# A change to a kernel

A Trainium2 kernel in Tile. Each change is traced through the code before it is run; then its result is given, and at the end why.

## The inputs

From the reference program:

~~~python
D_MODEL = 1024
BATCH = 1
SEQ = 512
DEPTH = 2
GRID_W = 64
CTX_LEN = 256
Q_BLOCK = 128
ROPE_BASE = 10000.0
LN_EPS = 1e-5
RMS_EPS = 1e-6
MLA_HEADS = 8
MLA_Q_RANK = 256
MLA_KV_RANK = 128
MLA_NOPE_DIM = 64
MLA_ROPE_DIM = 32
MLA_V_DIM = 64
MLA_SCALE = (MLA_NOPE_DIM + MLA_ROPE_DIM) ** -0.5
HG_HEADS = 4
HG_KEY_DIM = 128
HG_VAL_DIM = 128
HG_CHUNK = 64
HG_SCALE = HG_KEY_DIM ** -0.5
DIFF_HEADS = 4
DIFF_HEAD_DIM = 64
DIFF_V_DIM = 2 * DIFF_HEAD_DIM
DIFF_SCALE = DIFF_HEAD_DIM ** -0.5
BRANCH_WIDTH = 512
N_BRANCHES = 3
FF_HIDDEN = -(-8 * D_MODEL // (3 * 256)) * 256
DEEPNORM_ALPHA = (2 * DEPTH) ** 0.25
DEEPNORM_BETA = (8 * DEPTH) ** -0.25
IN_SPLITS = (
    MLA_Q_RANK, MLA_KV_RANK, MLA_ROPE_DIM,
    HG_HEADS * HG_KEY_DIM, HG_HEADS * HG_KEY_DIM,
    HG_HEADS * HG_KEY_DIM, HG_HEADS * HG_VAL_DIM,
    HG_HEADS * HG_VAL_DIM,
    DIFF_HEADS * 2 * DIFF_HEAD_DIM, DIFF_HEADS * 2 * DIFF_HEAD_DIM, DIFF_HEADS * DIFF_V_DIM,
)
~~~

The reference program's inputs, by name, type and shape:

~~~text
x: float32 [1, 512, 1024]
c: float32 [1, 1024]
ctx: float32 [1, 256, 1024]
c_ctx: float32 [1024]
w_mod: float32 [2, 1024, 6144]
b_mod: float32 [2, 6144]
w_in: float32 [2, 1024, 4512]
mla_q_norm: float32 [2, 256]
mla_kv_norm: float32 [2, 128]
w_uq: float32 [2, 256, 768]
w_ukv: float32 [2, 128, 1024]
hg_lb_logits: float32 [2, 2, 512]
hg_norm: float32 [2, 128]
diff_lambda: float32 [2, 4, 64]
diff_subln: float32 [2, 128]
w_branch: float32 [2, 3, 512, 1024]
w_gate: float32 [2, 3, 1024, 1024]
b_gate: float32 [2, 3, 1024]
w_o: float32 [2, 1024, 1024]
ln1_g: float32 [2, 1024]
ln1_b: float32 [2, 1024]
w_ff1: float32 [2, 1024, 5632]
w_ff2: float32 [2, 2816, 1024]
ln2_g: float32 [2, 1024]
ln2_b: float32 [2, 1024]
~~~

## The kernel

This version passes the check below. Parts that the changes do not touch are left out, as marked.

~~~python
import math
from contextlib import ExitStack
import numpy as np
import concourse.bass as bass
import concourse.tile as tile
from concourse import mybir
from concourse._compat import with_exitstack
F32 = mybir.dt.float32
F32R = mybir.dt.float32r
U8 = mybir.dt.uint8
AF = mybir.ActivationFunctionType
ALU = mybir.AluOpType
AX = mybir.AxisListType
P = 128
D = 1024
NK = 8
TX, TC, T = 512, 256, 768
XO = TC
DEPTH = 2
# ... lines 20 to 30 left out
XT = [2, 3, 4, 5]
CT = [0, 1]
def mmcost(n):
    return max(n, 250) * 0.000422
def rope_tables(rot):
    rows, gw = TX // 64, 64
# ... lines 37 to 41 left out
def const_arrays():
# ... lines 43 to 48 left out
        same = (i[:, None] // (2 * b)) == (i[None, :] // (2 * b))
# ... lines 50 to 67 left out
    rk = np.zeros((P, 4, 2, 32), np.float32)
# ... lines 69 to 75 left out
    sel = np.zeros((5, 2), np.float32)
    for j in range(2):
        sel[j, j] = sel[2 + j, j] = sel[4, j] = 1.0
    out["k_sel"] = sel
    cv = np.zeros((P, 8), np.float32)
# ... lines 81 to 86 left out
        self.clock, self.eng = clock, eng
# ... lines 88 to 92 left out
class Clock:
    def __init__(self, nc):
        self.nc = nc
        self.at = dict(tensor=0.0, vector=0.0, scalar=0.0, gpsimd=0.0, sync=0.0, dma=0.0)
# ... lines 97 to 107 left out
    def spans(ap):
        dims = [list(d) for d in ap.ap]
        pitch = dims[0][0]
        lo = ap.offset % pitch if pitch > 0 else ap.offset
# ... lines 112 to 120 left out
    def over(self, log, ap, eng=None):
# ... lines 122 to 129 left out
    def ready(self, *aps):
        return max(self.over(self.wrote, ap) for ap in aps)
# ... lines 132 to 135 left out
    def next(self, key, bufs):
        r = self.rings.get(key, ())
        return self.whole(r[-bufs]) if len(r) >= bufs else 0.0
# ... lines 139 to 143 left out
    def note(self, eng, op, a, k):
# ... lines 145 to 147 left out
        n = sizes[0] if eng == "tensor" else max(sizes[:3])
        start = self.at[eng]
        for x in ins:
            start = max(start, self.over(self.wrote, x, eng if eng == "tensor" else None))
# ... lines 152 to 154 left out
        start = max(start, self.over(self.used, outs[0], eng))
        if op == "dma_start":
            self.at[eng] = start + (0.53 if eng == "sync" else 1.1)
            self.at["dma"] = max(self.at["dma"], start + 0.6) + outs[0].size() * 4 / 360e3
            end = self.at["dma"] + 1.4
        else:
            if eng == "tensor":
                slow = op == "transpose" or n < 250 or ins[0].dtype == F32
                c, lat = max(n * (0.00084 if slow else 0.000422), 0.03) * (2 if ins[0].dtype == F32 and op != "transpose" and n < 250 else 1), 0.2
            elif eng == "vector":
                c, lat = 0.065 + n * (0.00052 if op == "tensor_copy" else 0.00065 if op == "tensor_scalar" else 0.00105), 0.15
            elif eng == "scalar":
# ... lines 167 to 170 left out
            self.at[eng] = start + c
            end = start + c + lat
        for o in outs:
            self.mark(self.wrote, o, end, eng)
        for x in ins + outs:
            self.mark(self.used, x, end, eng)
class At:
    def __init__(self, t):
        self.t = t
class Need:
    def __init__(self, tok):
        self.tok = tok
class Job:
    def __init__(self, body, load=None, n=0, eng="vector", cost=0.0):
        self.body, self.load, self.n, self.eng, self.cost = body, load, n, eng, cost
# ... lines 186 to 191 stand in the diff
        self.nc = self.ck = Clock(tc.nc)
        self.cnt = 0
        self.done = set()
        ec = ctx.enter_context
        self.cp = ec(tc.tile_pool(name="const", bufs=1))
        self.wp = ec(tc.tile_pool(name="wp", bufs=2, reuse_waits="tile"))
        self.hp = ec(tc.tile_pool(name="hp", bufs=2, reuse_waits="tile"))
        self.sp = ec(tc.tile_pool(name="sp", bufs=22, reuse_waits="tile"))
        self.smp = ec(tc.tile_pool(name="smp", bufs=16, reuse_waits="tile"))
        self.pp = ec(tc.tile_pool(name="pp", bufs=2, space=bass.MemoryType.PSUM, reuse_waits="tile"))
        self.dp = ec(tc.tile_pool(name="dp", bufs=1, space=bass.MemoryType.DRAM))
        self.kp = self.fp = None
        self.kctx = self.fctx = None
        self.jobs, self.side, self.every, self.tick = [], [], 0, 0
        self.jpos = 0
        self.cur = None
        self.wjobs = []
# ... lines 209 to 215 stand in the diff
        self.cnt += 1
        return f"{s}{self.cnt}"
    def slab(self, dt=F32):
        return self.sp.tile([P, T], dt, tag="s", name=self.nm("s"))
    def k6(self, shape, dt=F32):
        return self.ck.ring("k", 8, self.kp.tile(shape, dt, tag="k", name=self.nm("k")))
    def sm(self, n):
        return self.smp.tile([P, n], F32, tag=f"sm{n}", bufs=12 if n <= 2 else 3, name=self.nm("sm"))
    def bank(self):
        return self.ck.ring("b", 4, self.pp.tile([P, 512], F32, tag="b", bufs=4, name=self.nm("b")))
    def sbank(self):
        return self.ck.ring("S", 2, self.pp.tile([P, 1024], F32, tag="S", bufs=2, name=self.nm("S")))
    def dram(self, shape):
        return self.dp.tile(shape, F32, name=self.nm("d"))
    def ln4(self):
        return self.fp.tile([P, D], F32, tag="ln", bufs=6, name=self.nm("ln"))
    def openF(self):
        self.fctx = ExitStack()
        self.fp = self.fctx.enter_context(self.tc.tile_pool(name=self.nm("F"), bufs=4, reuse_waits="tile"))
    def closeF(self):
        self.fctx.close()
        self.fp = None
    def openM(self):
        self.kctx = ExitStack()
        self.kp = self.kctx.enter_context(self.tc.tile_pool(name=self.nm("M"), bufs=8, reuse_waits="tile"))
# ... lines 241 to 243 left out
    def add(self, job):
        if self.side and job.load is not None and self.every:
            self.tick += 1
            while self.tick >= self.every and self.side:
                self.tick -= self.every
                j = self.side.pop(0)
                self._add(j)
                while self.side and self.side[0].load is None:
                    self._add(self.side.pop(0))
        self._add(job)
    def _add(self, job):
        self.jobs.append(job)
        if job.load is not None:
            job.widx = len(self.wjobs)
            self.wjobs.append(job)
    def flush_side(self):
        while self.side:
            self._add(self.side.pop(0))
# ... lines 262 to 268 stand in the diff
            elif self.rawout[0] < 3:
                pool, j.rk, tag, bufs = self.wp, 0, "wr", 3
            elif j.late and self.fp is not None and self.rawout[1] < 1:
                pool, j.rk, tag, bufs = self.fp, 1, "wrf", 1
            else:
                return
            self.rawout[j.rk] += 1
            j.raw = self.ck.ring(tag, bufs, pool.tile([P, D], F32, tag=tag, bufs=bufs, name=self.nm("wr")))
            j.load(j.raw)
            self.wload += 1
    def split_w(self, hi, lo, raw, eng=None):
        nc = self.nc
        nc.scalar.copy(hi, raw)
        (eng or nc.vector).tensor_tensor(lo, raw, hi.bitcast(F32), ALU.subtract)
    def do_conv(self, upto):
        self.pump()
# ... lines 285 to 292 stand in the diff
            j.hi = self.ck.ring("wh", 3, self.wp.tile([P, D], F32R, tag="wh", bufs=3, name=self.nm("wh")))
            j.lo = self.ck.ring("wl", 3, self.wp.tile([P, D], F32R, tag="wl", bufs=3, name=self.nm("wl")))
            self.split_w(j.hi[:, :j.n], j.lo[:, :j.n], j.raw[:, :j.n], getattr(self.nc, j.eng))
            self.rawout[j.rk] -= 1
            self.wconv += 1
            self.pump()
    def ahead(self, i, n):
        while n and i + 1 < len(self.wjobs):
            i += 1
            n -= self.wjobs[i].conv is None
        return i + 1
    def dstep(self):
        if self.cur is None:
# ... lines 306 to 309 left out
            if job.load is not None:
                self.do_conv(self.ahead(job.widx, 1))
            self.cur = (job, job.body(job), [0], [None], self.jpos - 1)
            self.spent = 0.0
        job, gen, n, need, _ = self.cur
        if need[0] is not None:
            if need[0] not in self.done:
# ... lines 317 to 319 left out
        if self.modq and self.ck.ready(self.modq[0][0]()) <= self.ck.at["tensor"]:
            self.modq.pop(0)[1]()
        if job.load is not None and n[0] == 2 and not job.defer:
            self.do_conv(self.ahead(job.widx, 2))
        try:
            r = next(gen)
# ... lines 326 to 328 left out
        if isinstance(r, Need):
            if r.tok not in self.done:
# ... lines 331 to 335 left out
    def until(self, tok):
        while tok not in self.done:
            c = self.dstep()
            assert c is not None, (tok, self.cur and self.cur[3])
    def weave(self, lgen):
        owed = 0.0
        for r in lgen:
            if isinstance(r, Need):
                self.until(r.tok)
                owed = min(owed, 0.0)
                continue
            if isinstance(r, At):
                while self.ck.at["tensor"] < r.t - 0.1 and self.dstep() is not None:
                    pass
                continue
            owed += r
            while owed > 0.3:
                c = self.dstep()
                if c is None:
                    owed = 0.0
                    break
                owed -= c
    def drain(self):
        while self.jpos < len(self.jobs) or self.cur is not None:
            c = self.dstep()
            assert c is not None, self.cur[3]
    def split(self, hi, lo, src, lo_eng=None):
        nc = self.nc
        nc.scalar.copy(hi, src)
        (lo_eng or nc.vector).tensor_tensor(lo, src, hi.bitcast(F32), ALU.subtract)
# ... lines 366 to 370 left out
    def fm_body(self, nk, rhs, groups, evac, m=P, wofs=0, needs=None):
        def body(job):
            hi = job.hi[:].rearrange("p (k n) -> p k n", k=NK)
            lo = job.lo[:].rearrange("p (k n) -> p k n", k=NK)
            yield from self.fm_groups(lambda k: (hi[:, wofs + k, :m], lo[:, wofs + k, :m]), nk, rhs, groups, evac, m, needs)
        return body
    def fm_groups(self, wt, nk, rhs, groups, evac, m=P, needs=None):
        for gi, (o, n) in enumerate(groups):
            if needs:
                yield Need(needs[gi])
            ps = self.bank()
# ... lines 382 to 387 left out
            evac(ps, o, n)
            yield (6 if nk % 2 == 0 else 3) * mmcost(n)
    def hrhs(self, h):
        hi, lo = h
        return lambda k, o, n: (hi[:, k, o:o + n], lo[:, k, o:o + n])
    def load_fm(self, w, kt):
        def load(raw):
            n = w.shape[1]
            self.nc.sync.dma_start(
                raw[:].rearrange("p (k n) -> p k n", k=NK)[:, :kt, :n], w.rearrange("(k p) n -> p k n", p=P))
        return load
    def setup(self):
# ... lines 400 to 452 stand in the diff
        mv = self.mask[:].rearrange("p a b -> p (a b)")
        for a, b in ((0, 512), (512, NLEV * P)):
            mf = self.slab()
            nc.sync.dma_start(mf[:, :b - a], I["k_mask"][:, a:b])
            nc.vector.tensor_copy(mv[:, a:b], mf[:, :b - a])
        self.rm = cp.tile([P, TX], F32, name="rm")
        nc.sync.dma_start(self.rm[:], I["k_rope_m"])
        self.rk = cp.tile([P, 4, 2, 32], F32, name="rk")
        nc.sync.dma_start(self.rk[:].rearrange("p a b c -> p (a b c)"), I["k_rope_k"])
        cv = self.colv[0]
        lg = cv[:, 29:45].rearrange("p (a d n) -> p a d n", a=2, d=2)
        l0, l1 = lg[:, :, 0], lg[:, :, 1]
        def t8(s):
            return cp.tile([P, 2, 4], F32, name=s)
# ... lines 467 to 481 left out
        for l in range(DEPTH):
            li = 0.8 - 0.6 * math.exp(-0.3 * l)
            dl = self.slab()
            nc.gpsimd.dma_start(dl[:, :256], I["diff_lambda"][l:l + 1].rearrange("o a b -> o (a b)").to_broadcast([P, 256]))
            dv = dl[:, :256].rearrange("p (a b c) -> p a b c", a=2, b=2)
            pr = dl[:, 256:384].rearrange("p (a c) -> p a c", a=2)
            nc.vector.tensor_tensor(pr, dv[:, :, 0], dv[:, :, 1], ALU.mult)
            s2 = self.sm(2)
            nc.vector.tensor_reduce(s2[:], pr, AX.X, ALU.add)
            nc.scalar.activation(s2[:], s2[:], AF.Exp)
            nl = cp.tile([P, 1], F32, name=f"nlam{l}")
            nc.vector.tensor_sub(nl[:], s2[:, 1:2], s2[:, 0:1])
            nc.vector.tensor_scalar(nl[:], nl[:], -li, None, ALU.add)
            self.nlam.append(nl)
# ... lines 496 to 502 stand in the diff
        def post(mr):
            p2 = self.bank()
            if sec in (2, 5):
                nc.tensor.matmul(p2[:2, :], self.sel[:], mr[:5, :512], start=True, stop=True)
                gs = self.slab()
                nc.scalar.copy(gs[:2, :512], p2[:2, :])
                nc.sync.dma_start(self.grow[l][:, 0 if sec == 2 else 1, half * 512:(half + 1) * 512], gs[:2, :512])
            else:
                for q in range(4):
                    nc.tensor.transpose(p2[:, q * 8:q * 8 + 5], mr[:5, q * P:(q + 1) * P], self.ident[:5, :5])
                tv = self.sm(32)
                nc.vector.tensor_copy(tv[:].rearrange("p (q e) -> p q e", q=4)[:, :, :5],
                                      p2[:, :32].rearrange("p (q e) -> p q e", q=4)[:, :, :5])
                t4 = tv[:].rearrange("p (q e) -> p q e", q=4)
                si = {0: 0, 1: 1, 3: 2, 4: 3}[sec]
                dst = self.mc[l][:, si, half * 4:half * 4 + 4, :]
                nc.vector.tensor_tensor(dst, t4[:, :, 0:2], t4[:, :, 2:4], ALU.add)
                nc.vector.tensor_tensor(dst, dst, t4[:, :, 4:5].to_broadcast([P, 4, 2]), ALU.add)
                if si in (1, 3):
                    nc.vector.tensor_scalar(dst, dst, 1.0, None, ALU.add)
            self.done.add(f"mod{l}_{blk}")
        def mk(u):
            w = I["w_mod"][l][u * 256:(u + 1) * 256, blk * 512:(blk + 1) * 512]
            def load(raw):
                nc.sync.dma_start(raw[:].rearrange("p (k n) -> p k n", k=2), w.rearrange("(k p) n -> p k n", p=P))
            def body(job):
                if u == 0:
                    st["ps"] = self.bank()
                    st["mr"] = self.slab()
# ... lines 532 to 549 stand in the diff
        st = {}
        sec, half = blk // 2, blk % 2
        def fin():
            if sec in (2, 5):
                st["gs"] = gs = self.bc()
                nc.sync.dma_start(gs[:2, 512:], I["b_mod"][l:l + 1, blk * 512:(blk + 1) * 512].to_broadcast([2, 512]))
            hi, lo = (self.fp.tile([P, D], F32R, tag="ln", bufs=6, name=self.nm("ln")) for _ in range(2))
            acc = st["acc"]
            self.split(hi[:], lo[:], acc[:])
            st["hl"] = hi, lo
        def post():
            hi, lo = st["hl"]
            ps = self.bank()
            for j, (v, w) in enumerate(((0, hi), (1, hi), (0, lo), (1, lo))):
                nc.tensor.matmul(ps[:2, :], self.e2[:, v, :], w[:, v * 512:(v + 1) * 512], start=(j == 0), stop=(j == 3))
            if sec in (2, 5):
                gs = st["gs"]
                nc.vector.tensor_tensor(gs[:2, :512], ps[:2, :], gs[:2, 512:], ALU.add)
                nc.sync.dma_start(self.grow[l][:, 0 if sec == 2 else 1, half * 512:(half + 1) * 512], gs[:2, :512])
                self.done.add(f"mod{l}_{blk}")
            else:
                st["gs"] = gs = self.bc()
                nc.scalar.copy(gs[:2, :512], ps[:2, :])
        def post2():
            gs = st["gs"]
            p2 = self.bank()
            for q in range(4):
                nc.tensor.transpose(p2[:, q * 2:q * 2 + 2], gs[:2, q * P:(q + 1) * P], self.ident[:2, :2])
            si = {0: 0, 1: 1, 3: 2, 4: 3}[sec]
            dst = self.mc[l][:, si, half * 4:half * 4 + 4, :]
            nc.vector.tensor_tensor(dst, p2[:, :8].rearrange("p (q e) -> p q e", q=4),
                                    self.bmT[l][:, blk * 4:blk * 4 + 4].unsqueeze(2).to_broadcast([P, 4, 2]), ALU.add)
            if si in (1, 3):
                nc.vector.tensor_scalar(dst, dst, 1.0, None, ALU.add)
            self.done.add(f"mod{l}_{blk}")
        def mk(u):
            w = I["w_mod"][l][u * 256:(u + 1) * 256, blk * 512:(blk + 1) * 512]
            def load(raw):
                nc.sync.dma_start(raw[:].rearrange("p (k n) -> p k n", k=2), w.rearrange("(k p) n -> p k n", p=P))
            def conv(job):
                if u == 0:
                    st["acc"] = self.ln4()
                acc = st["acc"]
                for k2 in range(2):
                    rv = job.raw[:, k2 * 512:(k2 + 1) * 512]
                    c0, c1 = (self.cact[:, v * 8 + 2 * u + k2:v * 8 + 2 * u + k2 + 1] for v in range(2))
                    a0, a1 = acc[:, :512], acc[:, 512:]
                    if u == 0 and k2 == 0:
                        nc.vector.tensor_scalar(a0, rv, c0, None, ALU.mult)
                        nc.scalar.activation(a1, rv, AF.Identity, scale=c1)
                    else:
                        nc.vector.scalar_tensor_tensor(a0, rv, c0, a0, ALU.mult, ALU.add)
                        nc.scalar.activation(rv, rv, AF.Identity, scale=c1)
                        nc.gpsimd.tensor_tensor(a1, a1, rv, ALU.add)
            def body(job):
                yield 0.0
                if u == 3:
                    self.modq += [(lambda: st["acc"], fin), (lambda: st["hl"][1], post)]
                    if sec not in (2, 5):
                        self.modq.append((lambda: st["gs"], post2))
            j = Job(body, load, 1024)
            j.conv = conv
            return j
        return [mk(u) for u in range(4)]
    def mod_flush(self):
        def body(job):
# ... lines 616 to 625 stand in the diff
        sh, sc = self.mc[l][:, 2 * which], self.mc[l][:, 2 * which + 1]
        if ln is None:
            self.ab[key] = (sc, sh)
            return
        g = self.colv[ln[0]][:, ln[1]:ln[1] + 8].unsqueeze(2).to_broadcast([P, NK, 2])
        b = self.colv[ln[0]][:, ln[1] + 8:ln[1] + 16].unsqueeze(2).to_broadcast([P, NK, 2])
        A, B = (self.cp.tile([P, NK, 2], F32, name=self.nm("ab")) for _ in range(2))
        nc.vector.tensor_tensor(A[:], sc, g, ALU.mult)
        nc.vector.tensor_tensor(B[:], sc, b, ALU.mult)
        nc.vector.tensor_tensor(B[:], B[:], sh, ALU.add)
# ... lines 636 to 673 stand in the diff
        isx = t in XT
        c0 = 0 if (isx or l == 0) else 256
        h = self.h
        ts = slice(t * P, (t + 1) * P)
        yield At(max(self.ck.ready(h[1][:, :, ts]), self.ck.next("S", 2)))
        sp = self.sbank()
        for k in range(NK):
            wh, wl = self.b1w[k]
            self.mm3(sp[:, c0:416], h[0][:, k, ts], h[1][:, k, ts], wh[:, c0:416], wl[:, c0:416], k == 0, k == NK - 1)
        if not first:
            yield At(max(self.ck.ready(self.b1q[0][3]), self.ck.next("b", 4)))
            self.b1_post()
        cn = self.slab()
        ss, v = self.sm(2), self.sm(2)
        if c0 == 0:
            nc.scalar.activation(cn[:, 0:256], sp[:, 0:256], AF.Square, accum_out=ss[:, 0:1])
        else:
            nc.vector.memset(ss[:, 0:1], 1.0)
        nc.scalar.activation(cn[:, 256:384], sp[:, 256:384], AF.Square, accum_out=ss[:, 1:2])
        nc.vector.tensor_tensor(v[:], ss[:], self.vec[:, 0:2], ALU.mult)
        nc.vector.tensor_scalar(v[:], v[:], RMS_EPS, None, ALU.add)
        rs = self.sm(2)
        nc.gpsimd.tensor_tensor(rs[:], v[:], self.mhalf[:, 0:2], ALU.pow)
        if isx:
            ti = t - 2
            nc.vector.tensor_tensor(cn[:, 384:416], sp[:, 384:416], self.rk[:, ti, 0], ALU.mult)
            nc.vector.tensor_tensor(cn[:, 416:432], sp[:, 400:416], self.rk[:, ti, 1, 0:16], ALU.mult)
            nc.vector.tensor_tensor(cn[:, 432:448], sp[:, 384:400], self.rk[:, ti, 1, 16:32], ALU.mult)
            nc.vector.tensor_add(cn[:, 384:416], cn[:, 384:416], cn[:, 416:448])
        else:
            nc.vector.tensor_copy(cn[:, 384:416], sp[:, 384:416])
        if c0 == 0:
            nc.scalar.activation(cn[:, 0:256], sp[:, 0:256], AF.Identity, scale=rs[:, 0:1])
        nc.vector.tensor_scalar(cn[:, 256:384], sp[:, 256:384], rs[:, 1:2], None, ALU.mult)
        self.b1q.append((l, t, c0, cn))
    def b1_post(self):
        nc = self.nc
        l, t, c0, cn = self.b1q.pop(0)
        ps = self.bank()
# ... lines 713 to 717 left out
        cv = self.colv[l]
# ... lines 719 to 724 left out
    def b1_finish(self, l):
# ... lines 726 to 729 left out
        for j in range(3):
            hi, lo = self.slab(F32R), self.slab(F32R)
# ... lines 732 to 736 left out
    def uq_jobs(self, l):
        nc, I = self.nc, self.I
# ... lines 739 to 741 left out
        for half in range(2):
            w = I["w_uq"][l][:, half * 384:(half + 1) * 384]
            def load(raw, w=w):
                rv = raw[:].rearrange("p (k h n) -> p k h n", k=2, h=4)
# ... lines 746 to 750 left out
            def body(job, half=half):
                yield Need(f"cq{l}")
                hi = job.hi[:].rearrange("p (k h n) -> p k h n", k=2, h=4)
                lo = job.lo[:].rearrange("p (k h n) -> p k h n", k=2, h=4)
# ... lines 755 to 772 left out
        def load(raw):
            w = I["w_ukv"][l].rearrange("p (h a n) -> p a h n", h=8, a=2)
            rv = raw[:].rearrange("p (a h n) -> p a h n", a=2, h=8)
            for a in range(2):
                nc.sync.dma_start(rv[:, a], w[:, a])
        def body(job):
# ... lines 779 to 808 left out
    def win_jobs(self, l, names):
        nc = self.nc
        offs = dict(hq=O_HQ, ff=O_FF, fb=O_FB, hi=O_HI, hg=O_HG, dq=O_DQ, dk=O_DK, dv=O_DV)
        for nmj, j in names:
# ... lines 813 to 817 left out
            def body(job, nmj=nmj, j=j, groups=groups, park=park, ctxn=ctxn):
# ... lines 819 to 829 left out
    def mla(self, l):
        nc, ck = self.nc, self.ck
# ... lines 832 to 834 left out
        self.cr = None
        tiles = []
# ... lines 837 to 844 left out
        def prep_load(h):
            raw, rk = self.slab(), self.slab()
# ... lines 847 to 850 left out
        def prep(h):
            raw, rk = st.pop(("raw", h))
# ... lines 853 to 857 left out
        def sA(i):
            h, t, nkc = tiles[i]
            q, k = st["q", h], kt[h % 2]
            S = SS[i % 2]
# ... lines 862 to 865 left out
        def sB(i):
            h, t, nkc = tiles[i]
            S = SS[i % 2]
            n = nkc * P
            mx, sm, pr = self.sm(1), self.sm(1), self.slab()
# ... lines 871 to 873 left out
        def sB2(i):
            h, t, nkc = tiles[i]
            n = nkc * P
            pr, sm = st.pop(("E", i))
# ... lines 878 to 881 left out
        def sC(i, part):
# ... lines 883 to 897 left out
            dh, dl = ph[:, cs[0]:cs[0] + m, qo:qo + P], pl[:, cs[0]:cs[0] + m, qo:qo + P]
# ... lines 899 to 956 left out
    def diff(self, l):
        nc, ck = self.nc, self.ck
        o0 = 0 if l == 0 else XO
        tiles = []
# ... lines 961 to 974 left out
        def prep_qk(h):
            rq, rqs, rk, rks, rv = st["raw", h]
# ... lines 977 to 981 left out
            lo, hi = slice(0, 64), slice(64, 128)
# ... lines 983 to 1004 left out
        def sA(i, mp):
            h, t, nkc = tiles[i]
            qab, kab, ql = st["qk", h]
            S = SS[mp]
# ... lines 1009 to 1014 left out
        def sB(i, mp):
            h, t, nkc = tiles[i]
            S = SS[mp]
            n = nkc * P
            mx, sm, pr = self.sm(1), self.sm(1), self.slab()
# ... lines 1020 to 1091 left out
        for _ in prep_qk(0):
# ... lines 1093 to 1135 left out
    def hgrn(self, l):
        nc, ck = self.nc, self.ck
# ... lines 1138 to 1147 left out
        def gen(h):
            r = st.pop(("raw", h))
            KK, QQ, TT = self.k6([P, 2, T]), self.k6([P, 2, T]), self.k6([P, 2, T])
# ... lines 1151 to 1165 left out
            sg = self.slab()
# ... lines 1167 to 1173 left out
                    nc.tensor.transpose(ps[:, j * P:(j + 1) * P], r["hi"][:, (gg + j) * P:(gg + j + 1) * P], self.ident[:])
# ... lines 1175 to 1195 left out
            for lv in range(NLEV):
# ... lines 1197 to 1214 left out
                if lv % 2 == 0:
                    dst = spare[:, :2 * nb]
                else:
                    dst = TT[:].rearrange("p d n -> p (d n)")[:, :2 * nb]
# ... lines 1219 to 1249 left out
            order = [[0, 1, 2, 3, 4, 5], [1, 0, 5, 4, 3, 2]]
            kvp = {}
            for s0, s1 in ((0, 2), (2, 4), (4, 5)):
# ... lines 1253 to 1262 left out
                for step in range(s0, s1):
                    for d in range(2):
                        c, nx = order[d][step], order[d][step + 1]
                        dst = Ss[d][:, nx * P:(nx + 1) * P]
# ... lines 1267 to 1310 left out
    def merge_jobs(self, l, br, seq):
        nc, I = self.nc, self.I
# ... lines 1313 to 1316 left out
        def yprep():
            st["y"] = []
            for j in range(4):
                raw = self.slab()
# ... lines 1321 to 1327 left out
        for o in range(8):
            def gate(job, o=o):
                sg = self.slab()
# ... lines 1331 to 1337 left out
            def bran(job, o=o):
                sg = st.pop(("sg", o))
# ... lines 1340 to 1356 left out
                else:
                    hi, lo = self.slab(F32R), self.slab(F32R)
# ... lines 1359 to 1370 left out
    def sweep_jobs(self, key, w, nk, tiles, lhs, use_s, needs=()):
# ... lines 1372 to 1374 left out
        for k in range(nk):
            def load(raw, k=k):
                nc.sync.dma_start(raw[:], w[k * P:(k + 1) * P, :])
            def body(job, k=k):
# ... lines 1379 to 1404 left out
    def bc(self):
        return self.fp.tile([P, D], F32, tag="bc", bufs=3, name=self.nm("bc"))
# ... lines 1407 to 1456 left out
    def ff1_jobs(self, l):
        nc, I = self.nc, self.I
# ... lines 1459 to 1463 left out
        for j in range(NFF):
# ... lines 1465 to 1476 left out
            def up(job, j=j, st=st):
# ... lines 1478 to 1481 left out
                if "late" in st:
                    job.defer = True
                    yield from self.fm_body(NK, self.hrhs2, groups[:1], evac)(job)
                    yield from st["late"]
                    yield from self.fm_body(NK, self.hrhs2, groups[1:], evac)(job)
                else:
                    yield from self.fm_body(NK, self.hrhs2, groups, evac)(job)
                if j == NFF - 1:
                    self.done.add(f"act{l}")
            w = I["w_ff1"][l]
            self.add(Job(gate, self.load_fm(w[:, j * P:(j + 1) * P], NK), 1024))
            self.add(Job(up, self.load_fm(w[:, FF + j * P:FF + (j + 1) * P], NK), 1024))
    def hrhs2(self, k, o, n):
        return self.h2[0][:, k, o:o + n], self.h2[1][:, k, o:o + n]
    def act_split(self, k, o, n):
        key = (o, n)
        def get(kk):
            d = self.actp.setdefault(key, {})
            if kk < NFF and kk not in d:
                hi = self.fp.tile([P, TX], F32R, tag="ac", bufs=4, name=self.nm("ac"))
                lo = self.fp.tile([P, TX], F32R, tag="ac", bufs=4, name=self.nm("ac"))
                self.split(hi[:, :n], lo[:, :n], self.act[kk][:, o:o + n], self.nc.vector)
                d[kk] = (hi, lo)
            return d.get(kk)
        r = get(k)
        get(k + 1)
        self.actp[key].pop(k)
        sh = lambda ts: slice(ts.start - o, ts.stop - o)
        return (lambda ts: r[0][:, sh(ts)]), (lambda ts: r[1][:, sh(ts)])
def build(ctx, tc, I, out):
    nc = tc.nc
    K = Kern(ctx, tc, I, out)
    K.acc, K.actp, K.mpark, K.m = {}, {}, {}, {}
    res = {}
    for t in range(6):
# ... lines 1517 to 1541 stand in the diff
    nhg = [(a, j) for j in range(4) for a in ("ff", "fb", "hq", "hi", "hg")]
    with tc.manual_schedule():
# ... lines 1544 to 1559 stand in the diff
            K.openM()
            if l == 0:
                K.uq_jobs(l)
                K.win_jobs(l, ndiff[3:])
            if l == 0:
                K.side, K.every = sum([K.mod_block(0, b) for b in range(4, 12)], []) + K.mod_flush(), 1
            K.win_jobs(l, nhg)
            e1 = len(K.jobs)
            K.merge_jobs(l, 0, 0)
            K.merge_jobs(l, 2, 1)
            e2 = len(K.jobs)
            K.merge_jobs(l, 1, 2)
            K.flush_side()
            sets = [("wa", XT[:2])] + ([("wb", XT[2:]), ("wc", CT)] if full else [("wb", XT[2:3]), ("wc", XT[3:])])
            ml = lambda k: ((lambda ts: K.m[k][0][:, ts]), (lambda ts: K.m[k][1][:, ts]))
            prev = None
            for i, (nm_, tl) in enumerate(sets):
                K.sweep_jobs(f"{nm_}{l}", I["w_o"][l], NK, tl, ml, [1, 1], [f"ev_{prev}"] if prev else [])
                prev = f"{nm_}{l}"
            K.flush_side()
            def lm(l=l):
                yield from K.mla(l)
                yield from K.diff(l)
                yield from K.hgrn(l)
            K.weave(lm())
            K.until(f"m{l}_2")
# ... lines 1586 to 1589 left out
            x1d = {t: K.dram([P, D]) for t in order}
            x2d = {t: K.dram([P, D]) for t in order}
# ... lines 1592 to 1608 left out
            def ln1(l=l):
# ... lines 1610 to 1614 left out
                for nm_, tl in sets:
                    key = f"{nm_}{l}"
# ... lines 1617 to 1676 left out
            res = x2d
# ... lines 1678 to 1682 left out
_INS = ["x", "c", "ctx", "c_ctx", "w_mod", "b_mod", "w_in", "mla_q_norm", "mla_kv_norm", "w_uq", "w_ukv", "hg_lb_logits",
        "hg_norm", "diff_lambda", "diff_subln", "w_branch", "w_gate", "b_gate", "w_o", "ln1_g", "ln1_b", "w_ff1", "w_ff2",
        "ln2_g", "ln2_b"]
def kernel(**inputs):
# ... lines 1687 to 1690 left out
    src = {n: np.ascontiguousarray(inputs[n]) for n in _INS}
    src.update(const_arrays())
    for name, a in src.items():
        arrays[f"in_{name}_dram"] = a
        aps[name] = nc.dram_tensor(f"in_{name}_dram", a.shape, mybir.dt.from_np(a.dtype), kind="ExternalInput").ap()
# ... lines 1696 to 1700 left out
~~~

## The check

Each version is built for the chip and then run in the instruction-level simulator with its race detector on. The run must end, and the outputs must be finite and agree with the reference within bounds. A version can fail by a data race, a semaphore race, a deadlock, NaN or inf, wrong values, a read of memory that it has not written, or a refusal by the build. The simulator fills memory that was never written with NaN and refuses most reads of bytes that still belong to an earlier tile. Tile gives a tile its slot at its first write; tiles of one tag take their slots in the order in which the code first writes them, while other ready work may be reordered; a deadlock over slots is found when the kernel is built. The race detector takes semaphore waits and drains, with what follows from them, as order. Queue order serves between TensorE's matmuls and transposes, except in the row-tile case below; on another engine it does not order a compute instruction's write after an earlier compute instruction's read, whatever the distance. It also counts as data races, when nothing orders them, two engines on one PSUM bank and 32-partition quadrant, reads included; two matmuls from different row tiles of one tiling mode into one bank and quadrant; and two Pool instructions in which different Q7 cores both read or both write the same 16 partitions, the cores being counted from each operand's start partition. A wait on an engine's compute instruction covers its earlier compute instructions. Most reads of SBUF or PSUM bytes last written under another tensor's name are refused, padding included.

## Change 1, to the kernel above

~~~diff
--- before.py
+++ after.py
@@ -186,6 +186,7 @@
         self.raw = self.hi = self.lo = None
         self.defer = self.late = False
         self.conv = None
+        self.hold = False
 class Kern:
     def __init__(self, ctx, tc, I, out):
         self.ctx, self.tc, self.I, self.out = ctx, tc, I, out
@@ -209,7 +210,6 @@
         self.wload = self.wconv = 0
         self.rawout = [0, 0, 0]
         self.loflip = 0
-        self.modpost = None
         self.modq = []
         self.b1q = []
     def nm(self, s):
@@ -262,7 +262,7 @@
     def pump(self):
         while self.wload < len(self.wjobs):
             j = self.wjobs[self.wload]
-            if j.conv is not None:
+            if j.conv is not None and not j.hold:
                 if self.rawout[2] == 2:
                     return
                 pool, j.rk, tag, bufs = self.fp, 2, "ln", 6
@@ -285,8 +285,11 @@
         while self.wconv < min(upto, len(self.wjobs)):
             j = self.wjobs[self.wconv]
             if j.conv is not None:
+                if j.raw is None:
+                    return
                 j.conv(j)
-                self.rawout[j.rk] -= 1
+                if not j.hold:
+                    self.rawout[j.rk] -= 1
                 self.wconv += 1
                 self.pump()
                 continue
@@ -400,53 +403,66 @@
         nc, I, cp = self.nc, self.I, self.cp
         self.ident = cp.tile([P, P], F32, name="ident")
         nc.sync.dma_start(self.ident[:], I["k_ident"])
-        self.vec = cp.tile([P, 8], F32, name="vec")
-        nc.sync.dma_start(self.vec[:], I["k_vec"])
-        self.sel = cp.tile([5, 2], F32, name="sel")
-        nc.sync.dma_start(self.sel[:], I["k_sel"])
+        rows = self.slab()
+        nc.sync.dma_start(rows[0:8, :P], I["c"].rearrange("o (n p) -> (o n) p", p=P))
+        nc.sync.dma_start(rows[8:16, :P], I["c_ctx"].rearrange("(n p) -> n p", p=P))
+        ps = self.bank()
+        nc.tensor.transpose(ps[:, :16], rows[:16, :P], self.ident[:16, :16])
+        sg = self.sm(16)
+        nc.scalar.activation(sg[:], ps[:, :16], AF.Sigmoid)
+        ca = self.cact = cp.tile([P, 16], F32, name="cact")
+        nc.vector.tensor_mul(ca[:], ps[:, :16], sg[:])
+        self.mc = [cp.tile([P, 4, NK, 2], F32, name=f"mc{l}") for l in range(DEPTH)]
         self.ab = {}
-        self.mhalf = cp.tile([P, 8], F32, name="mhalf")
-        nc.vector.memset(self.mhalf[:], -0.5)
-        self.colv, self.mc, self.bmT = [], [], []
-        for l in range(DEPTH):
-            rows = self.slab()
-            nc.sync.dma_start(rows[0:2, :P], I["mla_q_norm"][l].rearrange("(n p) -> n p", p=P))
-            nc.sync.dma_start(rows[2:3, :P], I["mla_kv_norm"][l:l + 1])
-            nc.sync.dma_start(rows[3:4, :P], I["hg_norm"][l:l + 1])
-            nc.sync.dma_start(rows[4:5, :P], I["diff_subln"][l:l + 1])
-            nc.sync.dma_start(rows[5:29, :P], I["b_gate"][l].rearrange("b (n p) -> (b n) p", p=P))
-            nc.sync.dma_start(rows[29:45, :P], I["hg_lb_logits"].rearrange("a d (n p) -> (a d n) p", p=P))
-            nc.sync.dma_start(rows[45:53, :P], I["c"].rearrange("o (n p) -> (o n) p", p=P))
-            nc.sync.dma_start(rows[53:61, :P], I["c_ctx"].rearrange("(n p) -> n p", p=P))
-            for j, nm_ in enumerate(("ln1_g", "ln1_b", "ln2_g", "ln2_b")):
-                nc.sync.dma_start(rows[61 + 8 * j:69 + 8 * j, :P], I[nm_][l:l + 1].rearrange("o (n p) -> (o n) p", p=P))
-            ps = self.bank()
-            nc.tensor.transpose(ps[:, :93], rows[:93, :P], self.ident[:93, :93])
-            nc.sync.dma_start(rows[:48, P:2 * P], I["b_mod"][l].rearrange("(n p) -> n p", p=P))
-            nc.tensor.transpose(ps[:, 128:176], rows[:48, P:2 * P], self.ident[:48, :48])
-            bm = cp.tile([P, 48], F32, name=f"bmT{l}")
-            nc.vector.tensor_copy(bm[:], ps[:, 128:176])
-            self.bmT.append(bm)
-            cv = cp.tile([P, 96], F32, name=f"colv{l}")
-            nc.vector.tensor_copy(cv[:, :93], ps[:, :93])
-            self.colv.append(cv)
-            self.mc.append(cp.tile([P, 4, NK, 2], F32, name=f"mc{l}"))
-        cv = self.colv[0]
-        sg = self.sm(16)
-        nc.scalar.activation(sg[:], cv[:, 45:61], AF.Sigmoid)
-        ca = self.cact = cp.tile([P, 16], F32, name="cact")
-        nc.vector.tensor_mul(ca[:], cv[:, 45:61], sg[:])
         self.c4 = cp.tile([P, NK, 4], F32R, name="c4")
         cav = ca[:].rearrange("p (a k) -> p k a", a=2)
         nc.scalar.copy(self.c4[:, :, 0:2], cav)
         nc.vector.tensor_tensor(self.c4[:, :, 2:4], cav, self.c4[:, :, 0:2].bitcast(F32), ALU.subtract)
+        self.grow = [self.dram([2, 2, D]) for _ in range(DEPTH)]
+    def setup_rows(self):
+        nc, I, cp = self.nc, self.I, self.cp
+        dma = nc.gpsimd.dma_start
+        self.vec = cp.tile([P, 8], F32, name="vec")
+        dma(self.vec[:], I["k_vec"])
+        self.sel = cp.tile([5, 2], F32, name="sel")
+        dma(self.sel[:], I["k_sel"])
+        self.rows = []
+        for l in range(DEPTH):
+            rows = self.slab()
+            dma(rows[0:2, :P], I["mla_q_norm"][l].rearrange("(n p) -> n p", p=P))
+            dma(rows[2:3, :P], I["mla_kv_norm"][l:l + 1])
+            dma(rows[3:4, :P], I["hg_norm"][l:l + 1])
+            dma(rows[4:5, :P], I["diff_subln"][l:l + 1])
+            dma(rows[5:29, :P], I["b_gate"][l].rearrange("b (n p) -> (b n) p", p=P))
+            dma(rows[29:45, :P], I["hg_lb_logits"].rearrange("a d (n p) -> (a d n) p", p=P))
+            for j, nm_ in enumerate(("ln1_g", "ln1_b", "ln2_g", "ln2_b")):
+                dma(rows[61 + 8 * j:69 + 8 * j, :P], I[nm_][l:l + 1].rearrange("o (n p) -> (o n) p", p=P))
+            dma(rows[45:61, :P], I["b_mod"][l, 0:2048].rearrange("(n p) -> n p", p=P))
+            dma(rows[:48, P:2 * P], I["b_mod"][l].rearrange("(n p) -> n p", p=P))
+            self.rows.append(rows)
+    def setup_cols(self):
+        nc, cp = self.nc, self.cp
+        self.mhalf = cp.tile([P, 8], F32, name="mhalf")
+        nc.vector.memset(self.mhalf[:], -0.5)
+        self.colv, self.bmT = [], []
+        for l in range(DEPTH):
+            rows = self.rows[l]
+            ps = self.bank()
+            nc.tensor.transpose(ps[:, :93], rows[:93, :P], self.ident[:93, :93])
+            nc.tensor.transpose(ps[:, 128:176], rows[:48, P:2 * P], self.ident[:48, :48])
+            cv = cp.tile([P, 96], F32, name=f"colv{l}")
+            nc.vector.tensor_copy(cv[:, :93], ps[:, :93])
+            self.colv.append(cv)
+            bm = cp.tile([P, 48], F32, name=f"bmT{l}")
+            nc.vector.tensor_copy(bm[:], ps[:, 128:176])
+            self.bmT.append(bm)
+        self.rows = None
         e2 = self.sm(4)
         nc.vector.memset(e2[:], 0.0)
         nc.vector.memset(e2[:, 0:1], 1.0)
         nc.vector.memset(e2[:, 3:4], 1.0)
         self.e2 = cp.tile([P, 2, 2], F32R, name="e2")
         nc.scalar.copy(self.e2[:].rearrange("p a b -> p (a b)"), e2[:])
-        self.grow = [self.dram([2, 2, D]) for _ in range(DEPTH)]
     def setup_late(self):
         nc, I, cp = self.nc, self.I, self.cp
         self.mask = cp.tile([P, NLEV, P], U8, name="mask")
@@ -496,7 +512,7 @@
             sg = cp.tile([P, 1], F32, name=f"subg{l}")
             nc.vector.tensor_scalar(sg[:], self.colv[l][:, 4:5], 1.0 - li, None, ALU.mult)
             self.subg.append(sg)
-    def mod_block(self, l, blk):
+    def mod_block(self, l, blk, direct=False):
         nc, I = self.nc, self.I
         st = {}
         sec, half = blk // 2, blk % 2
@@ -532,18 +548,25 @@
                     nc.sync.dma_start(st["mr"][4:5, :512], I["b_mod"][l:l + 1, blk * 512:(blk + 1) * 512])
                 ps, mr = st["ps"], st["mr"]
                 for k2 in range(2):
+                    if job.conv is not None:
+                        nc.tensor.matmul(ps[:2, :], self.cact[:].rearrange("p (a k) -> p k a", a=2)[:, 2 * u + k2, :],
+                                         job.raw[:, k2 * 512:(k2 + 1) * 512], start=False, stop=False)
+                        continue
                     for wi, wt in enumerate((job.hi, job.lo)):
                         nc.tensor.matmul(ps[:4, :], self.c4[:, 2 * u + k2, :], wt[:, k2 * 512:(k2 + 1) * 512],
                                          start=(u == 0 and k2 == 0 and wi == 0), stop=(u == 3 and k2 == 1 and wi == 1))
+                if job.conv is not None:
+                    self.rawout[job.rk] -= 1
                 yield 0.87
-                if u == 0 and self.modpost is not None:
-                    self.modpost()
-                    self.modpost = None
-                    yield 0.8
                 if u == 3:
                     nc.scalar.copy(mr[:4, :512], ps[:4, :])
-                    self.modpost = lambda: post(mr)
-            return Job(body, load, 1024, cost=0.87)
+                    self.modq.append((lambda: mr[:4], lambda: post(mr)))
+            j = Job(body, load, 1024)
+            if direct:
+                j.late = True
+                if u in (1, 2):
+                    j.conv, j.hold = (lambda j: None), True
+            return j
         return [mk(u) for u in range(4)]
     def mod_block_v(self, l, blk):
         nc, I = self.nc, self.I
@@ -616,10 +639,7 @@
             while self.modq:
                 self.modq.pop(0)[1]()
                 yield 0.4
-            if self.modpost is not None:
-                self.modpost()
-                self.modpost = None
-            yield 0.8
+            yield 0.1
         return [Job(body)]
     def affine(self, key, l, which, ln):
         nc = self.nc
@@ -636,38 +656,42 @@
         self.ab[key] = (A[:], B[:])
     def mod_tile(self, key, t, xo, h):
         nc = self.nc
+        hx = self.ln4()
+        for g in range(2):
+            yield from self.mod_half(key, t, xo, h, g, hx[:, g * 512:(g + 1) * 512], nc.scalar)
+    def mod_half(self, key, t, xo, h, g, hx, eng):
+        nc = self.nc
         cx = 0 if t in XT else 1
         A, B = self.ab[key]
-        hx = self.ln4()
-        for g in range(2):
-            yield At(max(self.ck.ready(xo), self.ck.next("b", 4)))
-            ps = self.bank()
-            for q in range(4):
-                k = 4 * g + q
-                nc.tensor.transpose(ps[:, q * P:(q + 1) * P], xo[:, k * P:(k + 1) * P], self.ident[:])
-            for q in range(4):
-                k = 4 * g + q
-                dst, src = hx[:, k * P:(k + 1) * P], ps[:, q * P:(q + 1) * P]
+        yield At(max(self.ck.ready(xo), self.ck.next("b", 4)))
+        ps = self.bank()
+        for q in range(4):
+            k = 4 * g + q
+            nc.tensor.transpose(ps[:, q * P:(q + 1) * P], xo[:, k * P:(k + 1) * P], self.ident[:])
+        for q in range(4):
+            k = 4 * g + q
+            dst, src = hx[:, q * P:(q + 1) * P], ps[:, q * P:(q + 1) * P]
+            if eng is nc.scalar:
                 nc.scalar.activation(dst, src, AF.Identity, scale=A[:, k, cx:cx + 1], bias=B[:, k, cx:cx + 1])
-            yield At(self.ck.ready(hx))
-            hv = hx[:, g * 512:(g + 1) * 512].rearrange("p (k n) -> p k n", k=4)
-            dh = h[0][:, 4 * g:4 * g + 4, t * P:(t + 1) * P]
-            dl = h[1][:, 4 * g:4 * g + 4, t * P:(t + 1) * P]
-            nc.scalar.copy(dh, hv)
-            nc.vector.tensor_tensor(dl, hv, dh.bitcast(F32), ALU.subtract)
+            else:
+                nc.vector.tensor_scalar(dst, src, A[:, k, cx:cx + 1], B[:, k, cx:cx + 1], ALU.mult, ALU.add)
+        yield At(self.ck.ready(hx))
+        hv = hx.rearrange("p (k n) -> p k n", k=4)
+        dh = h[0][:, 4 * g:4 * g + 4, t * P:(t + 1) * P]
+        dl = h[1][:, 4 * g:4 * g + 4, t * P:(t + 1) * P]
+        nc.scalar.copy(dh, hv)
+        nc.vector.tensor_tensor(dl, hv, dh.bitcast(F32), ALU.subtract)
     def new_h(self):
         return [self.hp.tile([P, NK, T], F32R, tag="h", name=self.nm("h")) for _ in range(2)]
-    def b1_weights(self, l):
-        nc = self.nc
-        self.b1w = []
-        for u in range(4):
-            raw = self.ln4()
-            rv = raw[:, :832].rearrange("p (k n) -> p k n", k=2)
-            nc.sync.dma_start(rv, self.I["w_in"][l][u * 256:(u + 1) * 256, 0:416].rearrange("(k p) n -> p k n", p=P))
-            for k in range(2):
-                hi, lo = self.slab(F32R), self.slab(F32R)
-                self.split_w(hi[:, :416], lo[:, :416], rv[:, k, :])
-                self.b1w.append((hi, lo))
+    def b1_load(self, l, u, dma):
+        raw = self.bc()
+        dma(raw[:, :832].rearrange("p (k n) -> p k n", k=2), self.I["w_in"][l][u * 256:(u + 1) * 256, 0:416].rearrange("(k p) n -> p k n", p=P))
+        return raw
+    def b1_conv(self, raw):
+        for k in range(2):
+            hi, lo = self.slab(F32R), self.slab(F32R)
+            self.split_w(hi[:, :416], lo[:, :416], raw[:, k * 416:(k + 1) * 416])
+            self.b1w.append((hi, lo))
     def b1_tile(self, l, t):
         nc = self.nc
         first = not self.b1q
@@ -1517,25 +1541,38 @@
         res[t] = I["ctx"][0, t * P:(t + 1) * P] if t < 2 else I["x"][0, (t - 2) * P:(t - 1) * P]
     order = XT + CT
     def entry(l):
-        K.b1_weights(l)
+        K.b1w = []
         K.cr = [K.slab() for _ in range(4)]
-    def start0():
-        xin = {}
-        for t in order[:4]:
-            xin[t] = K.ln4()
-            nc.sync.dma_start(xin[t][:], res[t])
-        entry(0)
-        for i, t in enumerate(order + [None]):
-            if t is not None:
-                if t not in xin:
-                    xin[t] = K.ln4()
-                    nc.sync.dma_start(xin[t][:], res[t])
-                yield from K.mod_tile("in0", t, xin.pop(t), K.h)
-                if t == XT[-1]:
-                    K.done.add("hx0")
-            if i:
-                yield from K.b1_tile(0, order[i - 1])
+        raws = [K.b1_load(l, u, nc.sync.dma_start) for u in range(3)]
+        for u in range(4):
+            K.b1_conv(raws[u])
+            if u == 0:
+                raws.append(K.b1_load(l, 3, nc.sync.dma_start))
+    def start0(xin, raws):
+        K.b1w = []
+        for g in range(2):
+            for blk in ((2, 0), (3, 1))[g]:
+                yield Need(f"mod0_{blk}")
+            for i, t in enumerate(XT):
+                hx = K.fp.tile([P, TX], F32, tag="ac", bufs=4, name=K.nm("ac"))
+                yield from K.mod_half("in0", t, xin[t], K.h, g, hx[:], (K.nc.scalar, K.nc.vector)[i % 2])
+                if i < 2:
+                    yield At(K.ck.ready(raws[0]))
+                    K.b1_conv(raws.pop(0))
+                    if g == i == 0:
+                        raws.append(K.b1_load(0, 3, K.nc.sync.dma_start))
+            if g == 0:
+                K.setup_cols()
+                K.setup_late()
+                K.cr = [K.slab() for _ in range(4)]
+        K.done.add("hx0")
+        yield from K.b1_tile(0, XT[0])
+        for i, t in enumerate(CT):
+            yield from K.mod_tile("in0", t, xin[t], K.h)
+            yield from K.b1_tile(0, XT[1 + i])
         K.done.add("hc0")
+        for t in XT[3:] + CT:
+            yield from K.b1_tile(0, t)
         K.b1w = None
         yield from K.b1_finish(0)
     ndiff = [(a, j) for j in range(4) for a in ("dq", "dk", "dv")]
@@ -1544,16 +1581,22 @@
         K.openF()
         K.setup()
         for blk in (2, 0, 3, 1):
-            for j in K.mod_block(0, blk):
+            for j in K.mod_block(0, blk, True):
                 K.add(j)
         K.add(K.mod_flush()[0])
         K.h = K.new_h()
         K.win = {}
         K.win_jobs(0, ndiff[:3])
-        K.until("mod0_1")
-        K.setup_late()
+        K.pump()
+        K.setup_rows()
+        xin = {}
+        for t in order:
+            xin[t] = K.ln4()
+            K.nc.scalar.dma_start(xin[t][:], res[t])
+        raws = [K.b1_load(0, u, K.nc.scalar.dma_start) for u in range(3)]
         K.affine("in0", 0, 0, None)
-        K.weave(start0())
+        K.until("mod0_0")
+        K.weave(start0(xin, raws))
         for l in range(DEPTH):
             full = l == 0
             K.closeF()
~~~

### Trace

1. The diff in order.
 - `Job` gains `hold`, and `modpost` goes away in favour of `modq`.
 - `pump` sends held jobs to the `wr` or `wrf` rings instead of `ln`. `do_conv` returns on a missing raw and leaves `rawout` alone for held jobs.
 - `setup` is split. `setup` keeps `ident`, `cact`, `c4`, `mc` and `grow`; `setup_rows` loads on the gpsimd queue; `setup_cols` makes `colv`, `bmT`, `mhalf` and `e2`.
 - `mod_block` gains `direct`: the u=1 and u=2 jobs multiply `cact` by the raw weights.
 - `mod_tile` is split into `mod_half`, with a Vector variant. `b1_weights` becomes `b1_load` (tag `bc`, 3 slots) and `b1_conv`.
 - `entry`, `start0` and the start sequence are rewritten; six `ln` tiles hold the inputs, and tag `ac` (4 slots) holds the half tiles.

2. Weight ring. Are raws ever missing or overwritten? The wjobs are idx 0..15 in blocks 2, 0, 3, 1, then the window jobs.
 - First pump: 0, 1, 2 take `wr` (`rawout[0]`=3), and 3 takes `wrf` because `late` is set.
 - Job 0 calls `do_conv(ahead(0,1))`. `ahead` skips 1 and 2 because their `conv` is set, counts 3, and returns 4.
 - Conversion 0 drops `rawout[0]` to 2 and the pump loads 4. Holds 1 and 2 pass with raws present. Conversion 3 empties `wrf`, and the pump puts 5 there.
 - Job 0's second step asks up to 5, and conversion 4 lets 6 in. Body 1 drops the count to 2, and job 1's second step loads 7. Body 2 drops it again, and job 2's second step loads 8.
 - Job 4 asks up to 8: 5 (`wrf`), 6 and 7 are all loaded.

3. Middle and last trips of the same ring.
 - Conversion 7 lets 9 in. Conversion 8 lets 10 into `wr`. Body 5 frees `wrf`, and 11 takes it. Then 12 enters `wr` after body 6.
 - Job 8 needs 9, 10 and 11, all loaded; conversion 11 lets 13 in. Conversion 12 lets 14 in, and body 9 lets 15 into `wr`.
 - Body 10 lets window job 16 in. Job 12 needs 13, 14 and 15, which are present.
 - At most 3 `wr` and 1 `wrf` are live at any point. A held raw's decrement stands after its matmuls in code order, so the next tile of the ring follows its last reader. The new `return` is never taken on this path.

4. Does the direct matmul accumulate into the right rows? u=0 writes `ps[:4, :]` with `start` on its first matmul only. u=1 and u=2 write `ps[:2, :]` with `start=False`. u=3 continues on `ps[:4]`.
 - On the Trainium skill's PSUM page a matmul without the first flag adds where the bit is set, and bits are per quadrant and column. All 512 columns of quadrant 0 are set by u=0, so the direct products add.
 - Rows 0 and 1 are the two condition vectors. `sel`, and the sums in `post`, add rows j, 2+j and 4, so full-precision products placed only in rows 0:2 are counted once.
 - The stationary operand is `[128, 2]` with step 8 and the moving operand is 512 columns of fp32, one bank. Both operands are F32.

5. Does `post` through `modq` run in time? The entry is `(lambda: mr[:4], ...)`, and `mr[4:5]` is filled by the u=0 DMA.
 - `post` reads `ident`, written in `setup`, and `mc`. It uses `sel` only for sections 2 and 5, whose blocks come much later than `setup_rows`.
 - `mod_flush` empties `modq` before the window jobs, so `until("mod0_0")` and the `Need` on blocks 3 and 1 find their tokens. The accumulating `ps` and `p2` are two of four banks, with a third for `mod_half`.

6. Are all row bytes written before the 93-row transpose? Rows 0:2, 2:3, 3:4, 4:5, 5:29, 29:45, 45:61 (16 rows of `b_mod`, 2048/128) and 61:93 (four times 8) cover 0 to 92.
 - Columns P:2P get 48 rows. The two slabs live until `setup_cols`.
 - The activation input is now its own 16-row transpose; `c` is in columns 0:8 and `c_ctx` in 8:16, as the `a k` view wants.

7. Is anything used before its late creation? `colv` is read in `setup_late` and `b1_post`; `mhalf` and `vec` in `b1_tile`. `start0` runs `setup_cols` and `setup_late` after g=0, and the first `b1_tile` comes after g=1.
 - `affine` only stores views of `mc`. The g=0 halves read k 0..3, filled by blocks 2 and 0; g=1 reads k 4..7, filled by 3 and 1. The CT tiles come later still. `e2` and `bmT` serve `mod_block_v`, queued later.

8. `start0` slots. `ln`: six inputs fill all six slots. `mod_tile` for CT asks for a seventh only after both halves of every XT tile were transposed, so XT slots are free.
 - `bc`: three raws, the first converted before the fourth is loaded. `ac`: four half tiles per g, the g=1 ones following the g=0 splits.
 - `b1w` receives raws 0, 1 at g=0 and 2, 3 at g=1, so its eight entries are in k order. Tiles are 2; 3, 4; then 5, 0, 1: all six.
 - Slabs: 16 for the eight weight pairs, 4 `cr`, and 2 `rows` that are read before the last weights; with a few `mr` and temporaries this likely fits in 22.

9. `mod_half` operands. `tensor_scalar` reads PSUM, writes SBUF, and takes two `[P, 1]` fp32 scalars, which the Trainium skill's VectorE page allows when they share a dtype. If the proxy gave a new object each time, `eng is nc.scalar` would be false and the Vector form would compute the same affine. ScalarE and VectorE use one bank in turn and Tile orders that.

10. `entry` for layer 1. It loads three `bc` tiles, converts the first, loads the fourth, converts the rest. That alone fits three slots. Could another live `bc` tile, read only later, block the third load? The call site and the other `bc` users of the layer loop are in lines left out, so this cannot be closed or followed to a failure.

11. Space. The start F pool gains `bc` 12 KiB, `ac` 8 KiB and `wrf` 4 KiB over `ln`. `act_split` and `bc` give the later F pool the same `bc` and `ac` tags, and the start pool closes before `openM`. A total cannot be formed.

12. Forecast. No printed line leads to a certain fault. The riskiest new access is the held raw read by the direct matmul, closed by decrementing `rawout` only in `body`. The remaining doubt is `bc` sharing in `entry`, which would be a slot deadlock. The version is expected to pass.

Verdict before the run: it passes the check (chance of passing: 72 in 100).

### Result

The version passed the check.

## Why change 1 passed

A near version deadlocked:

~~~text
DeadlockException: Deadlock detected!
Tile bc67_286 (needed by I-287, InstDMACopy from kernel.py::688) is waiting for a slot of tag 'bc' of pool 'F1' (bufs=3); all of that tag's slots are held by bc24_153, bc25_155, bc26_157.
If the tiles on a line above must be live at the same time, raise bufs= for their tag or give some of them another tag.
  line 1739, in kernel: with tile.TileContext(nc) as tc:
~~~

From that version to this one:

~~~diff
--- before.py
+++ after.py
@@ -1560,4 +1560,6 @@
                     yield At(K.ck.ready(raws[0]))
                     K.b1_conv(raws.pop(0))
+                    if g == i == 0:
+                        raws.append(K.b1_load(0, 3, K.nc.sync.dma_start))
             if g == 0:
                 K.setup_cols()
@@ -1595,5 +1597,4 @@
         K.affine("in0", 0, 0, None)
         K.until("mod0_0")
-        raws.append(K.b1_load(0, 3, nc.sync.dma_start))
         K.weave(start0(xin, raws))
         for l in range(DEPTH):
~~~

The tightest place is tag `bc`. `bc()` gives it `bufs=3`, and `raws = [K.b1_load(0, u, K.nc.scalar.dma_start) for u in range(3)]` fills all three slots. Each raw's only printed reader is `b1_conv`, inside `start0`. In the passing version `K.b1_conv(raws.pop(0))` is written first, then `if g == i == 0:` appends `K.b1_load(0, 3, ...)`. The fourth DMA therefore waits only for the splits of raw 0, which precede it in the code. After that the list holds raws 1, 2 and 3, so `b1w` still receives its eight pairs in k order.

The near version wrote the fourth load before `K.weave(start0(xin, raws))`, ahead of every conversion. Its message names a DMA tile of tag `bc` in pool `F1` waiting, with all three slots held by bc24_153, bc25_155 and bc26_157. The waiter's line, kernel.py::688, is the `dma(...)` of `b1_load`. The holders are given by name only, but their numbers run on from 24 to 26, as the three loads of that one list give them, so they are the first three raws.

The rule behind it is in the check's statement of Tile: tiles of one tag are first written in code order, and a deadlock over slots is found when the kernel is built. Here `tc.manual_schedule()` also keeps each engine's written order, so a fourth load that waits for a slot holds up everything written behind it on its engine; in the near version it stood ahead of every reader of the first three. The message gives the slot count and the holders. The build stopped there, so nothing of the near version reached a simulator or a chip.

The trace in hindsight. The forecast was right. Step 8 decided it: "three raws, the first converted before the fourth is loaded" is the order that the near version broke. The recount of steps 2 and 3 agrees: 0, 1, 2 in `wr`, 3 in `wrf`, 4 after conversion 0, 8 after body 2, 13 after conversion 11, 15 in `wr`. Row coverage 0 to 92, the tile order and the added 12, 8 and 4 KiB also hold.

Step 10's doubt about another live `bc` tile in `entry` rested on left-out lines; the pass settles it for the build. Step 11's space total and step 8's slab count against 22 were not formed in full; the build accepted both. Step 12 named the held raw as riskiest, while the tighter margin was `bc`.

To carry over. When loads are hoisted under `tc.manual_schedule()` ahead of the code that consumes them, count the tiles of that tag written before the first consumer in code order and compare with `bufs`; if anything that this consumer waits for stands behind the load on its engine, write the load one past `bufs` after a consumer that frees a slot, or raise `bufs`.
